# A change to a kernel

A Trainium2 kernel in raw Bass. Each change is traced through the code before it is run; then its result is given, and at the end why.

## The inputs

From the reference program:

~~~python
D_MODEL = 1024
BATCH = 1
SEQ = 1024
DEPTH = 1
N_META = 16
RMS_EPS = 1e-6
MASK_VALUE = -1e30
LB_FLOOR = 1e-30
S5_WIDTH = D_MODEL // 4
S5_GROUP_CH = 16
S5_GROUPS = S5_WIDTH // S5_GROUP_CH
S5_STATE = 64
S5_DT_MIN = 1e-3
S5_DT_MAX = 1e-1
HGRN_WIDTH = D_MODEL // 4
HGRN_HEADS = 4
HGRN_HEAD_DIM = HGRN_WIDTH // HGRN_HEADS
HGRN_CHUNK = 64
ATTN_WIDTH = D_MODEL // 2
ATTN_HEADS = 4
ATTN_V_DIM = ATTN_WIDTH // ATTN_HEADS
ATTN_QK_DIM = ATTN_V_DIM // 2
ATTN_BLOCK = 128
ROPE_THETA = 10000.0
MIX_WIDTH = S5_WIDTH + HGRN_WIDTH + ATTN_WIDTH
IN_SECTION_WIDTHS = (S5_WIDTH, HGRN_WIDTH, HGRN_WIDTH, HGRN_WIDTH, HGRN_WIDTH, ATTN_WIDTH, ATTN_WIDTH, ATTN_WIDTH)
IN_WIDTH = sum(IN_SECTION_WIDTHS)
MOE_GROUPS = 4
MOE_EXPERTS_PER_GROUP = 4
MOE_EXPERTS = MOE_GROUPS * MOE_EXPERTS_PER_GROUP
MOE_TOP_K = 2
MOE_FF = 512
kernel_name = 'hymba_s5_hgrn2_diffattn_hmoe'
~~~

The reference program's inputs, by name, type and shape:

~~~text
x: float32 [1, 1024, 1024]
meta_tokens: float32 [16, 1024]
norm_mix_g: float32 [1, 1024]
w_in: float32 [1, 1024, 2816]
s5_lambda_re: float32 [1, 16, 64]
s5_lambda_im: float32 [1, 16, 64]
s5_log_dt: float32 [1, 16]
s5_b_re: float32 [1, 16, 64, 16]
s5_b_im: float32 [1, 16, 64, 16]
s5_c_re: float32 [1, 16, 16, 64]
s5_c_im: float32 [1, 16, 16, 64]
s5_d: float32 [1, 256]
s5_w_glu: float32 [1, 256, 512]
hgrn_lower_bounds: float32 [1, 256]
hgrn_norm_g: float32 [1, 64]
diff_lambda_q1: float32 [1, 64]
diff_lambda_k1: float32 [1, 64]
diff_lambda_q2: float32 [1, 64]
diff_lambda_k2: float32 [1, 64]
diff_subln_g: float32 [1, 128]
w_out: float32 [1, 1024, 1024]
norm_ffn_g: float32 [1, 1024]
moe_w_group: float32 [1, 1024, 4]
moe_b_group: float32 [1, 4]
moe_w_expert: float32 [1, 1024, 16]
moe_b_expert: float32 [1, 16]
moe_w_gate: float32 [1, 16, 1024, 512]
moe_w_up: float32 [1, 16, 1024, 512]
moe_w_down: float32 [1, 16, 512, 1024]
final_norm_g: float32 [1024]
~~~

## The kernel

This version passes the check below. Parts that the changes do not touch are left out, as marked.

~~~python
from contextlib import ExitStack
import numpy as np
import concourse.bass as bass
from concourse import mybir
F32 = mybir.dt.float32
F32R = mybir.dt.float32r
BF16 = mybir.dt.bfloat16
I32 = mybir.dt.int32
ACT = mybir.ActivationFunctionType
ALU = mybir.AluOpType
AX = mybir.AxisListType
P = 128
D = 1024
KD = D // P
META = 16
X = 1024
L = META + X
NT = X // P
EPS = 1e-6
# ... lines 20 to 28 left out
NG, NPG, NE, FF = 4, 4, 16, 512
SLOTS = X * 2
NB = (SLOTS + NE * (P - 1)) // P
LEAST = SLOTS // P
NB += NB % 2
C_ID, C_MASK, C_TRI, C_ONES, C_HM = 0, 128, 256, 384, 512
# ... lines 35 to 39 left out
P_GMIX, P_S5, P_D, P_LB, P_LAM = 0, 8, 56, 58, 60
# ... lines 41 to 45 left out
RING = 4
# ... lines 47 to 85 left out
def build(nc, a, out):
    ctx = ExitStack()
    with ctx:
        def sem(name):
            return ctx.enter_context(nc.semaphore(name))
        con = ctx.enter_context(nc.sbuf_tensor("con", [P, C_END], F32))
        par = ctx.enter_context(nc.sbuf_tensor("par", [P, P_END], F32))
        sml = ctx.enter_context(nc.sbuf_tensor("sml", [P, 604], F32))
# ... lines 94 to 101 left out
        ps = ctx.enter_context(nc.psum_tensor("ps", [P, 8, 512], F32))
# ... lines 103 to 110 left out
        ident = con[:, C_ID:C_ID + P]
# ... lines 112 to 168 left out
        def pool_project(pool, link):
            for h in range(2 * NS):
                pool_lower(pool, h)
                if h == 4:
                    pool.wait_ge(up_stored, 32)
                    nc.gpsimd.memset(TO, 0.0).then_inc(pool_filled, 1)
                if h == 17:
# ... lines 176 to 178 left out
                    nc.gpsimd.memset(RM[:, META::HC], 0.0).then_inc(pool_filled, 1)
                    nc.gpsimd.memset(QE0, 0.0).then_inc(pool_filled, 1)
        def slot_of(h):
            return 3 if h == 3 else (h - (h > 3)) % 3
        def pool_lower(pool, h):
            i = slot_of(h)
            pool.wait_ge(whi_ready, h + 1)
            nc.gpsimd.tensor_tensor(WLO[i], RAW[i], WHI[i].bitcast(F32), ALU.subtract).then_inc(wlo_ready, 1)
# ... lines 187 to 198 left out
        def sp_project(sp):
            for t in range(9):
# ... lines 201 to 205 left out
                if t == 0:
                    sp.dma_start(GAIN, a["norm_mix_g"].to_broadcast([P, D])).then_inc(params_loaded, 16)
# ... lines 208 to 219 left out
            sp.dma_start(GN, a["hgrn_norm_g"].to_broadcast([P, 64])).then_inc(params_loaded, 16)
# ... lines 221 to 246 left out
        def act_higher(act, h):
            i = slot_of(h)
            act.wait_ge(raw_loaded[i], 16 * sum(slot_of(x) == i for x in range(h + 1)))
            nc.scalar.copy(WHI[i], RAW[i]).then_inc(whi_ready, 1)
# ... lines 251 to 331 left out
        def dve_norm(dve, link, t):
            R = rows(t)
            dve.wait_ge(ssq_ready, t + 1)
            nc.vector.tensor_scalar(VAR[0:R, t:t + 1], SSQ[0:R, t:t + 1], 1.0 / D, EPS, ALU.mult, ALU.add).then_inc(var_ready, 1)
# ... lines 336 to 338 left out
        def dve_lower(dve, t):
            lo, hi = cols(t)
            for j in range(2):
                dve.wait_ge(xhi_ready, 2 * t + j + 1)
                nc.vector.tensor_tensor(XLO[:, 4 * j:4 * j + 4, lo:hi], ps[:, 6 + j, 0:4 * (hi - lo)].rearrange("p (k t) -> p k t", k=4),
                                        XHI[:, 4 * j:4 * j + 4, lo:hi].bitcast(F32), ALU.subtract).then_inc(xlo_ready, 1)
# ... lines 345 to 484 left out
        def take(*shape):
            nonlocal oS
            v = view(oS, *shape)
            oS += int(np.prod(shape))
            return v
# ... lines 490 to 520 left out
        pool_filled, to_loaded, up_stored, us_loaded = sem("pool_filled"), sem("to_loaded"), sem("up_stored"), sem("us_loaded")
# ... lines 522 to 524 left out
        late_loaded = sem("late_loaded")
# ... lines 526 to 536 left out
        def sp_s5_toeplitz(sp):
            sp.wait_ge(pool_filled, 1)
# ... lines 539 to 564 left out
        def act_s5_y(act, b):
# ... lines 566 to 568 left out
            nc.scalar.copy(YO[:, 4 * (b % 2):4 * (b % 2) + 4, :], ps[:, 6 + b % 2, :].rearrange("p (g n) -> p g n", g=4)).then_inc(y_copied, 1)
# ... lines 570 to 639 left out
        def dve_s5_maps(dve, link):
# ... lines 641 to 663 left out
            tt(GB, G3, H3, ALU.subtract).then_inc(g_ready, 1)
# ... lines 665 to 841 left out
        def sp_hgrn(sp):
            sp.dma_start(GS, a["subln_g"].to_broadcast([P, P])).then_inc(gains_loaded, 16)
# ... lines 844 to 852 left out
            sp.dma_start(WGLU, a["w_glu"].rearrange("(k p) n -> p k n", p=P)).then_inc(late_loaded, 16)
# ... lines 854 to 862 left out
        def pool_hgrn(pool, link):
            pool.wait_ge(proj_done, NJ)
            nc.gpsimd.memset(QE1, 0.0).then_inc(pool_filled, 1)
# ... lines 866 to 932 left out
        def act_outputs(act, hp):
            for h in range(2):
                act.wait_ge(o_done, 8 * hp + 7 + h)
                nc.scalar.copy(OH[:, :, P * hp + 64 * h:P * hp + 64 * h + 64], ps[:, 4 + h, :].rearrange("p (t v) -> p t v", t=NT)).then_inc(o_copied, 1)
# ... lines 937 to 942 left out
        def act_turned_outputs(act, hp):
            for h in range(2):
                act.wait_ge(ot_done, 2 * hp + h + 1)
                nc.scalar.copy(mix(2 + hp)[:, 512 * h:512 * h + 512], ps[:, 6 + h, :]).then_inc(hgrn_done, 1)
        def dve_hgrn_bounds(dve, link):
            tt, ts = nc.vector.tensor_tensor, nc.vector.tensor_scalar
            lb = par[:, P_LB:P_LB + 2]
            tt(LBD, lb, lb, ALU.subtract).then_inc(lb_dve, 1)
# ... lines 951 to 957 left out
        def dve_gates(dve, link):
# ... lines 959 to 975 left out
            dve.wait_ge(pool_filled, 2)
# ... lines 977 to 980 left out
        def dve_hgrn_first(dve, link):
# ... lines 982 to 992 left out
            dve.wait_ge(pool_filled, 3)
# ... lines 994 to 998 left out
        def dve_hgrn(dve, link):
            tt, ts, stt = nc.vector.tensor_tensor, nc.vector.tensor_scalar, nc.vector.scalar_tensor_tensor
            dve.wait_ge(proj_done, NJ)
            dve.wait_ge(pool_filled, 4)
# ... lines 1003 to 1048 left out
        def dve_gated_outputs(dve, link, hp):
# ... lines 1050 to 1053 left out
            ts(OMS[hp], OMS[hp], 1.0 / 64, EPS, ALU.mult, ALU.add).then_inc(oms_ready, 1)
# ... lines 1055 to 1069 left out
        def dve_level_step(dve, u, k):
# ... lines 1071 to 1097 left out
            tt(de[:, :, h:], cu[:, :, h:], ref, ALU.subtract).then_inc(d_ready, 1)
# ... lines 1099 to 1156 left out
        def pe_glu(pe, n):
            m, h = (2, 3, 0, 1)[n // 2], n % 2
            if n == 0:
                pe.wait_ge(late_loaded, 16)
# ... lines 1161 to 1170 left out
        def scores(pe, j):
# ... lines 1172 to 1177 left out
            for q_, lv in enumerate(LEVELS):
# ... lines 1179 to 1222 left out
        PR_ = [take(2, L) for _ in range(2)]
        AT = [take(9, P) for _ in range(2)]
        OA = take(2, 512)
        OSQA = take(512)
        assert oS <= oC + 2 * KD * FF
# ... lines 1228 to 1234 stand in the diff
        NMX, SUM, R0, R1, RW = (sml[:, 390 + 4 * i:394 + 4 * i] for i in range(5))
        ASS, HALF, ARS = sml[:, 412:416], sml[:, 416:420], sml[:, 420:424]
        SS2, VA2, SD2, RS2 = (sml[:, 8 * i:8 * i + 8] for i in range(4))
        BR = sml[:, 430:450]
        H1 = view(oV, NT, D)
        xn_d = nc.dram_tensor("xn_d", (X, D), F32, kind="Internal").ap()
        h1_d = nc.dram_tensor("h1_d", (X + P, D), F32, kind="Internal").ap()
        prd_ready, lam_sum, lame_ready, nlam_ready = (
            sem(n) for n in ("prd_ready", "lam_sum", "lame_ready", "nlam_ready"))
        qk_done, max_ready, exp_done, a_ready, ring_ready, ring_free = (
            sem(n) for n in ("qk_done", "max_ready", "exp_done", "a_ready", "ring_ready", "ring_free"))
        asq_ready, ams_ready, oa_ready = sem("asq_ready"), sem("ams_ready"), sem("oa_ready")
        ffn_loaded, xb_loaded = sem("ffn_loaded"), [sem("xb_loaded0"), sem("xb_loaded1")]
        out_done, h1_ready, ss2_ready, va2_ready, sd2_ready, rs2_ready, xn2_ready = (
            sem(n) for n in ("out_done", "h1_ready", "ss2_ready", "va2_ready", "sd2_ready", "rs2_ready", "xn2_ready"))
        xn2_stored, h1_stored = [sem("xn2_stored0"), sem("xn2_stored1")], [sem("h1_stored0"), sem("h1_stored1")]
        NJOB = 4 * NT
        NSTEP = NJOB + 9
        def tile_of(p):
            return NT - 1 - p
        def groups(i):
# ... lines 1256 to 1262 stand in the diff
            ring += [("o", n, None) for n in range(NJOB) if step_of("o", n) == step]
# ... lines 1264 to 1270 stand in the diff
            sp.dma_start(WO, a["w_out"].rearrange("(k p) n -> p k n", p=P)).then_inc(late_loaded, 16)
            sp.wait_ge(s5_done, 4)
            sp.dma_start(GF, a["norm_ffn_g"].to_broadcast([P, D])).then_inc(ffn_loaded, 16)
            sp.dma_start(WRT, a["w_router"].rearrange("(k p) n -> p k n", p=P)).then_inc(ffn_loaded, 16)
            sp.dma_start(BR, a["b_router"].to_broadcast([P, 20])).then_inc(ffn_loaded, 16)
# ... lines 1276 to 1278 left out
            for p in range(NT):
                rows_ = slice(P * tile_of(p), P * tile_of(p) + P)
                if p == NT - 1:
                    sp.wait_ge(ring_free, mix_at[NT - 1])
                    for i, w in enumerate(("w_gate", "w_up")):
                        sp.dma_start(WGU[:, 0:KD, i], a[w][0].rearrange("(k p) n -> p k n", p=P)).then_inc(first_loaded, 16)
                sp.wait_ge(h1_ready, p + 1)
                sp.dma_start(h1_d[rows_, :], H1R[:, p % 2]).then_inc(h1_stored[p % 2], 16)
                sp.wait_ge(xn2_ready, p + 1)
                sp.dma_start(xn_d[rows_, :], XN2[:, p % 2]).then_inc(xn2_stored[p % 2], 16)
                if p + 2 < NT:
                    sp.wait_ge(h1_stored[p % 2], 16 * (p // 2 + 1))
                    sp.wait_ge(ring_free, xt_at[p])
                    sp_residual(sp, p + 2)
        def sp_residual(sp, p):
            sp.dma_start(H1R[:, p % 2], a["x"][P * tile_of(p):P * tile_of(p) + P, :]).then_inc(xb_loaded[p % 2], 16)
        def pool_attention(pool, link):
            link(nc.gpsimd.memset(HALF, -0.5))
# ... lines 1297 to 1303 stand in the diff
                    link(nc.gpsimd.tensor_tensor(ARS, ASS, HALF, ALU.pow))
                    o = OA[:, p % 2].rearrange("p (h v) -> p h v", h=4)
                    link(nc.gpsimd.tensor_tensor(o, o, ARS.unsqueeze(2).to_broadcast([P, 4, P]), ALU.mult))
                    nc.gpsimd.tensor_tensor(o, o, GS8.unsqueeze(1).to_broadcast([P, 4, P]), ALU.mult).then_inc(oa_ready, 1)
                if p >= 1:
                    s = slice(tile_of(p - 1), tile_of(p - 1) + 1)
                    pool.wait_ge(ss2_ready, p)
                    link(nc.gpsimd.tensor_scalar(VA2[:, s], SS2[:, s], 1.0 / D, EPS, ALU.mult, ALU.add))
                    nc.gpsimd.tensor_tensor(RS2[:, s], VA2[:, s], HALF[:, 0:1], ALU.pow).then_inc(rs2_ready, 1)
        def dve_lambda(dve, link):
            dve.wait_ge(lame_ready, 1)
            link(nc.vector.tensor_tensor(NLAM, LAME[:, 1:2], LAME[:, 0:1], ALU.subtract))
# ... lines 1316 to 1342 left out
        def dve_maximum(dve, n, c):
# ... lines 1344 to 1346 left out
            nc.vector.tensor_reduce(NMX[:, 2 * (n % 2) + c:2 * (n % 2) + c + 1], logits(c)[:, KEY0:KEY0 + keys_of(n)], AX.X, ALU.max,
                                    negate=True).then_inc(max_ready, 1)
        def dve_combine(dve, link, j):
# ... lines 1350 to 1353 left out
            if j >= 2:
                dve.wait_ge(ring_free, out_at[j - 2])
# ... lines 1356 to 1359 left out
        def dve_means(dve, link, p):
# ... lines 1361 to 1364 left out
            nc.vector.tensor_scalar(ASS, ASS, 1.0 / P, EPS, ALU.mult, ALU.add).then_inc(ams_ready, 1)
        def dve_residual(dve, p):
            dve.wait_ge(out_done, p + 1)
            dve.wait_ge(xb_loaded[p % 2], 16 * (p // 2 + 1))
# ... lines 1369 to 1372 left out
        def dve_normed(dve, p):
# ... lines 1374 to 1379 left out
            nc.vector.scalar_tensor_tensor(XN2[:, p % 2], H1R[:, p % 2], RS2[:, tile_of(p):tile_of(p) + 1], GF, ALU.mult, ALU.mult).then_inc(xn2_ready, 1)
        def act_attention(act, link):
# ... lines 1382 to 1384 left out
            for n in range(NSTEP):
                if n < NJOB:
                    nk = keys_of(n)
                    while r < len(ring) and ring[r][0] == "t" and step_of(*ring[r][:2]) <= n:
                        act_ring(act, link, r)
                        r += 1
                    for c in range(2):
                        act.wait_ge(max_ready, 2 * n + c + 1)
                        if n >= 2:
                            act.wait_ge(a_ready, n - 1)
                            act.wait_ge(ring_ready, at_ready[n - 2])
# ... lines 1396 to 1401 left out
                while r < len(ring) and step_of(*ring[r][:2]) <= n:
# ... lines 1403 to 1406 left out
            assert r == len(ring)
        def act_square(act, p):
# ... lines 1409 to 1411 left out
            nc.scalar.activation(XN2[:, p % 2], H1R[:, p % 2], ACT.Square,
                                 accum_out=SS2[:, tile_of(p):tile_of(p) + 1]).then_inc(ss2_ready, 1)
        def act_ring(act, link, r):
            kind, n, g = ring[r]
# ... lines 1416 to 1418 left out
            if kind == "t":
                x = [v for v in g if v != "meta"]
                ins = None
                if x:
                    ins = nc.scalar.copy(AT[n % 2][:, x[0]:x[-1] + 1], b[:, 0:P * len(x)].rearrange("p (k q) -> p k q", q=P))
                if "meta" in g:
                    ins = nc.scalar.copy(AT[n % 2][0:META, 8], b[0:META, P * len(x):P * len(x) + P])
                ins.then_inc(ring_free, 1)
            elif kind == "o":
                p, h = n // 4, n % 4
                if h == 0 and p >= 2:
                    act.wait_ge(ring_ready, mix_at[p - 2])
                f(OA[:, p % 2, P * h:P * h + P], b[:, 0:P], ACT.Identity, scale=R1[:, 2 * (n % 2):2 * (n % 2) + 1]).then_inc(ring_free, 1)
                if h == 3:
                    act.wait_ge(ring_free, r + 1)
                    if p:
                        act.wait_ge(ams_ready, p)
                    f(OSQA, OA[:, p % 2], ACT.Square).then_inc(asq_ready, 1)
            elif kind == "m":
                t = tile_of(n)
# ... lines 1439 to 1444 stand in the diff
            for n in range(4, 8):
                pe_glu(pe, n)
            pe.wait_ge(o_copied, 4)
            pe_logits(pe, 0)
# ... lines 1449 to 1455 left out
            for n in range(NSTEP):
                if 0 < n < NJOB:
                    pe_logits(pe, n)
                while r < len(ring) and step_of(*ring[r][:2]) <= n:
# ... lines 1460 to 1481 left out
        def pe_ring(pe, r):
            kind, n, g = ring[r]
            if r >= 2:
                pe.wait_ge(ring_free, r - 1)
            b = slot(r)
            if kind == "t":
                pe.wait_ge(a_ready, n + 1)
                A = PR_[n % 2][:, 0]
                for j, v in enumerate(g):
                    if v == "meta":
                        mm = nc.tensor.transpose(b[0:META, P * j:P * j + P], A[:, 0:META], ident)
                    else:
                        mm = nc.tensor.transpose(b[:, P * j:P * j + P], A[:, META + P * v:META + P * v + P], ident)
            elif kind == "o":
                h = n % 4
                pe.wait_ge(ring_free, at_ready[n])
# ... lines 1498 to 1501 left out
            elif kind == "m":
                pe.wait_ge(oa_ready, n + 1)
                for j, h in enumerate(g):
                    mm = nc.tensor.transpose(b[:, P * j:P * j + P], OA[:, n % 2, P * h:P * h + P], ident)
            elif kind == "x":
# ... lines 1507 to 1517 stand in the diff
            if q == 0:
                pe.wait_ge(late_loaded, 32)
                if p:
                    pe.wait_ge(h1_ready, p)
            if q == 2:
                pe.wait_ge(ring_free, mix_at[p])
            for k in range(4 * late, 4 * late + 4):
                mm = nc.tensor.matmul(ps[:, 2 + 3 * h, :], mix(k)[:, P * t:P * t + P], WO[:, k, 512 * h:512 * h + 512],
                                      start=(k == 0), stop=(k == KD - 1))
# ... lines 1527 to 1529 left out
        LG = take(NT, 20)
        GM, GX, GS_, GP = take(NT), take(NT, 4), take(NT), take(NT)
        OHG, VAL, MX = take(NT, 4), take(NT, 4), take(NT)
        IG, M1, O1, M2, O2, E2 = take(NT, 4), take(NT), take(NT, 4), take(NT), take(NT, 4), take(NT)
        EXO = take(NT, 4, 4)
        OK1, OK2 = take(NT, NE), take(NT, NE)
        RK, CNT, BLK, BASE, BCMP = take(NT, NE), take(NE), take(NE), take(NE), take(NE, 8)
        SLF, BLKF, REM, HOT = take(2, NT), take(2, NT), take(2, NT), take(2 * NT, NB)
        HOTR = take(NT, P).rearrange("p a b -> p (a b)").bitcast(BF16).rearrange("p (n r) -> p n r", r=P)
        HOTB = take(2 * NT, NB).rearrange("p a b -> p (a b)").bitcast(BF16).rearrange("p (n i b) -> p n i b", i=2, b=NB)
        OKB = take(NT, NE // 2).rearrange("p a b -> p (a b)").bitcast(BF16).rearrange("p (t e) -> p t e", t=NT)
        BEFORE, ALL = (take(P // 2).bitcast(BF16) for _ in range(2))
        HOTW = take(2 * NT, 2 * NB).rearrange("p a b -> p (a b)").bitcast(BF16).rearrange("p (n i b) -> p n i b", i=4, b=NB)
        WPART = take(3, NT).rearrange("p a b -> p (a b)").bitcast(BF16).rearrange("p (i n) -> p i n", i=3)
        WREST, IXT, FREE = take(2 * NT), take(NB), take(NB)
        CB, ECMP, EBF, IXF = take(NE), take(NB, NE), take(NB), take(NB)
        NEW, OLD, RUN, PRV, BUF, NHALF, NPR = take(NB), take(NB), take(NB), take(NB), take(NB), take(1), take(1)
        PCMP = take(NB // 2)
        assert oS <= NT * D
# ... lines 1549 to 1563 left out
        def pe_route(pe):
# ... lines 1565 to 1570 left out
            for t in range(NT - 1):
                mm = nc.tensor.matmul(ps[:, 0, NE * (t + 1):P].rearrange("p (t e) -> p t e", e=NE), ALL,
                                      OKB[:, t].unsqueeze(1).to_broadcast([P, NT - 1 - t, NE]), start=False, stop=(t == NT - 2),
# ... lines 1574 to 1586 left out
        def dve_route(dve, link):
# ... lines 1588 to 1601 left out
            dve.wait_ge(ring_free, len(ring))
# ... lines 1603 to 1606 left out
            tt(GX, gl, b4(GM), ALU.subtract).then_inc(rt_gap, 1)
# ... lines 1608 to 1612 left out
            tt(E2, M2, M1, ALU.subtract).then_inc(rt_gap, 1)
# ... lines 1614 to 1642 left out
            for k in range(2):
                tt(HOTR[:, NT * k:NT * k + NT], fl[0][:, NT * k:NT * k + NT].to_broadcast([P, NT, P]),
                   IOTAP.unsqueeze(1).to_broadcast([P, NT, P]), ALU.is_equal).then_inc(slot_hot_ready, 1)
# ... lines 1646 to 1720 left out
        def take_split(n):
            nonlocal oS
            v = split[:, oS - NT * D:oS - NT * D + n]
            oS += n
            return v
        XH, XL = (take_split(2 * D).rearrange("p (b k q) -> p b k q", b=2, k=KD) for _ in range(2))
        HH, HLO = (take_split(FF).rearrange("p (k q) -> p k q", k=FF // P) for _ in range(2))
        WH, WL = ([take_split(D) for _ in range(RING)] for _ in range(2))
        SG, HE = take(FF), take(FF)
        XG = con[:, C_COS:C_COS + 2 * D].rearrange("p (b n) -> p b n", b=2)
        YE = par[:, P_B1:P_END]
        assert oS <= oC
        GFN = view(oC, D)
        NOUT = 3
        OUTB = view(oC + D, NOUT, D)
        OHT = xsplit[:, oC + 6 * D - O_X:oC + 8 * D - O_X].rearrange("p (b t q) -> p b t q", b=2, q=P)
        SQF = view(oC + 8 * D, D)
# ... lines 1738 to 1741 left out
        xgt_ready, xh_ready, xl_ready, sg_ready, he_ready, het_ready, hh_ready, hl_ready, ye_copied = (
            sem(n) for n in ("xgt_ready", "xh_ready", "xl_ready", "sg_ready", "he_ready", "het_ready", "hh_ready",
                             "hl_ready", "ye_copied"))
        wh_ready, wl_dve, wl_pool, chunk_used = sem("wh_ready"), sem("wl_dve"), sem("wl_pool"), sem("chunk_used")
        ix_seen, act_seen = sem("ix_seen"), sem("act_seen")
        ye_stored = sem("ye_stored")
        def chunks(last_block):
            return ([] if last_block else [("gu", k) for k in range(KD)]) + [("down", k) for k in range(FF // P)]
        def raw(kind, k, q):
            if isinstance(q, int):
                return WGU[:, q * KD + k].rearrange("p i n -> p (i n)")
            if kind == "gu":
                return WGU[:, bass.ds(q * KD + k, 1)].rearrange("p a i n -> p (a i n)")
            return WDN[:, bass.ds(q * (FF // P) + k, 1)].rearrange("p a n -> p (a n)")
        def by_dve(c0, place):
            return c0 // RING * (RING - 1) + place // RING * (RING - 1) + place % RING
        USED0 = 5
        def gu_used(b):
            return USED0 + KD if isinstance(b, int) and b == 0 else 12 * b + (USED0 + KD - FF // P)
        def down_used(b, last_block):
            return 12 * b + (USED0 + KD + FF // P + (0 if last_block else KD))
        def counts(b, place):
            if b is None:
                return place, by_dve(0, place), place // RING
            return b * 12 + (KD + place), b * 9 + by_dve(KD, place), b * 3 + (KD // RING + place // RING)
        def blocks(eng, body):
            for par in range(2):
                body(0, par, True, False)
            eng.wait_ge(tables_ready, 1)
            pairs = eng.value_load(npair[0:1, 0:1], min_val=0, max_val=(NB - LEAST) // 2) + LEAST // 2
            with eng.Fori(1, pairs - 1) as j:
                for par in range(2):
                    body(j, par, False, False)
            for par in range(2):
                body(pairs - 1, par, False, True)
# ... lines 1777 to 1782 stand in the diff
                for i, w in enumerate(("w_gate", "w_up")):
                    sp.dma_start(WGU[:, KD + 4 * half:KD + 4 * half + 4, i],
                                 a[w][1, 512 * half:512 * half + 512].rearrange("(k p) n -> p k n", p=P)).then_inc(w_loads[half], 16)
            for i in range(2):
                sp.wait_ge(xn2_stored[i], 16 * NT // 2)
                sp.wait_ge(h1_stored[i], 16 * NT // 2)
            sp.wait_ge(ring_free, xt_at[NT - 1])
            sp.wait_ge(first_loaded, 32)
            sp.dma_start(WDN[:, 0:FF // P], a["w_down"][0].rearrange("(k p) n -> p k n", p=P)).then_inc(first_loaded, 16)
            sp.wait_ge(xg_loaded[0], 16)
            sp.dma_start(WDN[:, FF // P:2 * FF // P], a["w_down"][1].rearrange("(k p) n -> p k n", p=P)).then_inc(wdn_loaded, 16)
            sp.wait_ge(first_loaded, 48)
            sp.wait_ge(tables_ready, 1)
            def body(j, par, first, last):
                b = 2 * j + par
                e, q, new, free, free_second, free_down = (sp.value_load(tab[0:1, bass.ds(b, 1)], min_val=0, max_val=hi)
                                   for tab, hi in ((eblk, NE - 1), (ebuf, 1), (enew, 1), (efree, 12 * NB), (efree2, 12 * NB), (edown, 12 * NB + 12)))
                for half in range(2):
                    sp.wait_ge(w_loads[half], 32 * b + 32)
                    sp.wait_ge(chunk_used, (free, free_second)[half])
                    for i, w in enumerate(("w_gate", "w_up")):
                        sp.dma_start(WGU[:, bass.ds(q * KD + 4 * half, 4), i],
                                     a[w][bass.ds(e, 1), 512 * half:512 * half + 512].rearrange("a (k p) n -> p (a k) n", p=P),
                                     cond=new).then_inc(w_loads[half], 16)
                sp.wait_ge(wdn_loaded, 16 * b + 16)
                sp.wait_ge(chunk_used, free_down)
                sp.dma_start(WDN[:, bass.ds(q * (FF // P), FF // P)], a["w_down"][bass.ds(e, 1)].rearrange("a (k p) n -> p (a k) n", p=P),
                             cond=new).then_inc(wdn_loaded, 16)
            return blocks(sp, body)
        def buffer_of(eng, b):
            return eng.value_load(ebuf[0:1, bass.ds(b, 1)], min_val=0, max_val=1)
        def buffers(eng, b, par, last):
            q = buffer_of(eng, b)
            return q, (buffer_of(eng, b + 1) if has(par, last, 1) else None)
        def pool_experts(pool):
            for t in range(2):
                pool.wait_ge(xn2_stored[t], 16 * NT // 2)
            def gather(b, par):
# ... lines 1821 to 1824 left out
                pool.indirect_dma_start(XG[:, par], None, xn_d, bass.IndirectOffsetOnAxis(ap=ixc[:, par:par + 1], axis=0)).then_inc(xg_loaded[par], 16)
# ... lines 1826 to 1832 left out
            def lower(b, place, kind, k, q):
                pool.wait_ge(wh_ready, counts(b, place)[0] + 1)
                pool.sem_inc(ix_seen, 1)
                nc.gpsimd.tensor_tensor(WL[place % RING], raw(kind, k, q), WH[place % RING].bitcast(F32), ALU.subtract).then_inc(wl_pool, 1)
            lower(None, RING - 1, "gu", RING - 1, 0)
# ... lines 1838 to 1842 left out
            def body(j, par, first, last):
                b = 2 * j + par
                q, q_next = buffers(pool, b, par, last)
                if par and last:
                    columns(b, par, True)
                if has(par, last, 2):
                    pool.wait_ge(xgt_ready, 2 * b + 2)
                    gather(b + 2, par)
                for place, (kind, k) in enumerate(chunks(not has(par, last, 1))):
                    if place % RING == RING - 1:
                        lower(b, place, kind, k, q_next if kind == "gu" else q)
                    if place == RING - 1 and not (par and last):
                        if not first:
                            pool.wait_ge(ye_stored, 16 * b - 16)
                        columns(b, par, False)
                    if place == 2 * RING - 1 and (par or not first):
                        pool.wait_ge(ye_copied, 2 * b)
                        pool.sem_inc(ix_seen, 1)
                        pool.indirect_dma_start(h1_d, bass.IndirectOffsetOnAxis(ap=sixc[:, 1 - par:2 - par], axis=0), YE, None,
                                                compute_op=ALU.add).then_inc(ye_stored, 16)
            return blocks(pool, body)
        def pe_experts(pe):
            def turn_x(j, par):
                pe.wait_ge(xg_loaded[par], 16 * (j + 1))
                for h in range(2):
                    for k in range(4):
                        mm = nc.tensor.transpose(ps[:, 6 + h, P * k:P * k + P], XG[:, par, P * (4 * h + k):P * (4 * h + k) + P], ident)
                    mm.then_inc(xgt_ready, 1)
            def product(b, place, k, n, hi, lo, bank):
                c, dve_parts, pool_parts = counts(b, place)
                first_rows = b is None and k == 0
                passes = ((hi, WH), (lo, WH), (hi, WL))
                if first_rows:
                    passes = ((hi, WH), (hi, WL), (lo, WH))
                pe.wait_ge(wh_ready, c + 1)
                for p_, (x, w) in enumerate(passes):
                    if w is WL:
                        if place % RING == RING - 1:
                            pe.wait_ge(wl_pool, pool_parts + 1)
                        else:
                            pe.wait_ge(wl_dve, dve_parts + 1)
                    elif p_ == 2:
                        pe.wait_ge(xl_ready, 2)
                    for h in range(2):
                        mm = nc.tensor.matmul(ps[:, bank + h, :], x, w[place % RING][:, 512 * h:512 * h + 512],
                                              start=(k == 0 and p_ == 0), stop=(k == n - 1 and p_ == 2))
                mm.then_inc(chunk_used, 1)
            def gate_up(b, par, turn):
# ... lines 1891 to 1893 left out
                else:
                    pe.wait_ge(xl_ready, 2 * b + 2)
                for k in range(KD):
                    product(turn, k, k, KD, XH[:, par, k], XL[:, par, k], 2 * par)
            pe.wait_ge(slots_ready, 1)
            pe.sem_inc(chunk_used, USED0)
            turn_x(0, 0)
# ... lines 1901 to 1913 stand in the diff
                if has(par, last, 2):
                    turn_x(j + 1, par)
                if (par or not first) and not (par and last):
# ... lines 1917 to 1923 stand in the diff
                c = counts(b, place)[0]
                if b is not None or place >= RING:
                    act.wait_ge(chunk_used, c + (USED0 - RING + 1))
                    act.sem_inc(act_seen, 1)
                nc.scalar.copy(WH[place % RING], raw(kind, k, q)).then_inc(wh_ready, 1)
            def copy_x(b, par):
                for h in range(2):
                    act.wait_ge(xgt_ready, 2 * b + 1 + h)
                    nc.scalar.copy(XH[:, par, 4 * h:4 * h + 4], ps[:, 6 + h, :].rearrange("p (k q) -> p k q", k=4)).then_inc(xh_ready, 1)
# ... lines 1933 to 1937 left out
            for k in range(RING):
# ... lines 1939 to 1941 left out
            for k in range(RING, KD):
# ... lines 1943 to 1946 left out
            def body(j, par, first, last):
                b = 2 * j + par
                q, q_next = buffers(act, b, par, last)
                for place, (kind, k) in enumerate(chunks(not has(par, last, 1))):
                    if kind == "gu" and k % 4 == 0:
                        act.wait_ge(w_loads[k // 4], 32 * b + 96)
                        act.sem_inc(act_seen, 1)
                    if (kind, k) == ("down", 0):
# ... lines 1955 to 1963 stand in the diff
                    copy_x(b + 2, par)
            pairs = blocks(act, body)
            nc.scalar.activation(SD2[:, 0:1], con[:, C_ONES:C_ONES + 1], ACT.Sqrt).then_inc(sd2_ready, 1)
            act.wait_ge(chunk_used, down_used(2 * pairs - 1, True))
            for h in range(2):
                nc.scalar.activation(XH[:, 1, 4 * h:4 * h + 4].rearrange("p k q -> p (k q)"), ps[:, h, :], ACT.Identity,
                                     scale=wcol[:, 1:2]).then_inc(sg_ready, 1)
        def dve_weights_lower(dve, b, place, kind, k, q):
            dve.wait_ge(wh_ready, counts(b, place)[0] + 1)
            nc.vector.tensor_tensor(WL[place % RING], raw(kind, k, q), WH[place % RING].bitcast(F32), ALU.subtract).then_inc(wl_dve, 1)
        def dve_rows_lower(dve, b, par):
            for h in range(2):
                dve.wait_ge(xh_ready, 2 * b + 1 + h)
                x = slice(4 * h, 4 * h + 4)
                nc.vector.tensor_tensor(XL[:, par, x], ps[:, 6 + h, :].rearrange("p (k q) -> p k q", k=4), XH[:, par, x].bitcast(F32),
                                        ALU.subtract).then_inc(xl_ready, 1)
        def dve_experts(dve, link):
            def lower(b, place, kind, k, q):
                dve_weights_lower(dve, b, place, kind, k, q)
            def x_lower(b, par):
                dve_rows_lower(dve, b, par)
# ... lines 1985 to 1990 stand in the diff
                if not b_is_first:
                    dve.wait_ge(ye_stored, 16 * b)
                for h in range(2):
                    nc.vector.tensor_scalar(YE[:, 512 * h:512 * h + 512], ps[:, 4 + h, :], wcol[:, par:par + 1], None, ALU.mult).then_inc(ye_copied, 1)
            def flat(v, par, h):
                return v[:, par, 4 * h:4 * h + 4].rearrange("p k q -> p (k q)")
            def output_lower(par, h):
                nc.vector.scalar_tensor_tensor(flat(XL, par, h), ps[:, h if par else 4 + h, :], wcol[:, par:par + 1], flat(XH, par, h).bitcast(F32),
                                               ALU.mult, ALU.subtract).then_inc(ye_copied, 1)
            def split_outputs_of(b, par):
                dve.wait_ge(chunk_used, down_used(b, False))
                dve.wait_ge(wcol_ready, b + 1)
                for h in range(2):
                    link(nc.vector.tensor_scalar(flat(XH, par, h), ps[:, 4 + h, :], wcol[:, par:par + 1], None, ALU.mult))
                    output_lower(par, h)
            def tokens_of_slots(b):
                dve.wait_ge(wcol_ready, b + 1)
                for k in range(2):
                    link(nc.vector.tensor_scalar(tok8[:, k], con[:, C_128J:C_128J + NT], -1.0, tokc[:, k:k + 1], ALU.mult, ALU.add))
                    nc.vector.tensor_tensor(OHT[:, k], IOTAS.unsqueeze(1).to_broadcast([P, NT, P]), tok8[:, k].unsqueeze(2).to_broadcast([P, NT, P]),
                                            ALU.is_equal).then_inc(slot_rows_ready, 1)
            dve_slot_hot(dve, link)
            for k in range(RING, KD):
                if k % RING < RING - 1:
                    lower(None, k, "gu", k, 0)
            hidden(0, 0)
            x_lower(1, 1)
            dve_slot_tables(dve, link)
            def body(j, par, first, last):
# ... lines 2020 to 2034 stand in the diff
                    x_lower(b + 2, par)
                if par and last:
                    tokens_of_slots(b)
            pairs = blocks(dve, body)
            for h in range(2):
                dve.wait_ge(sg_ready, 2 * pairs + (1 + h))
                output_lower(1, h)
        y_added, ob_ready = sem("y_added"), sem("ob_ready")
        out_stored = [sem(f"out_stored{i}") for i in range(NOUT)]
# ... lines 2044 to 2053 stand in the diff
            for i in range(NOUT):
                sp.wait_ge(out_stored[i], 16 * len(range(i, NT, NOUT)))
        def pe_final(pe, pairs):
            def terms(t, k):
                for h in range(2):
                    for v in (XH, XL):
                        mm = nc.tensor.matmul(ps[:, bank(t) + h, :], OHT[:, k, t], v[:, k, 4 * h:4 * h + 4].rearrange("p k q -> p (k q)"),
                                              start=(k == 0 and v is XH), stop=(k == 1 and v is XL))
                return mm
            pe.wait_ge(slot_rows_ready, 2)
            pe.wait_ge(ye_copied, 4 * pairs - 2)
            for t in range(3):
                terms(t, 0)
            pe.wait_ge(ye_copied, 4 * pairs)
# ... lines 2068 to 2071 left out
                terms(t, 1).then_inc(delta_ready, 1)
        def act_final(act):
            for t in range(NT):
                act.wait_ge(y_added, t + 1)
                nc.scalar.activation(SQF, H1[:, t], ACT.Square, accum_out=SS2[:, t:t + 1]).then_inc(ss2_ready, 1)
# ... lines 2077 to 2091 stand in the diff
                        dve.wait_ge(out_stored[s % NOUT], 16 * (s // NOUT))
                    nc.vector.scalar_tensor_tensor(OUTB[:, s % NOUT], H1[:, s], RS2[:, s:s + 1], GFN, ALU.mult, ALU.mult).then_inc(ob_ready, 1)
        def sp_rest(sp):
            sp_hgrn(sp)
# ... lines 2096 to 2142 left out
def layout(inputs):
    g = {k: np.asarray(v) for k, v in inputs.items()}
    par = np.zeros((P, P_END), np.float32)
    par[:, P_GMIX:P_GMIX + 8] = g["norm_ffn_g"].reshape(8, P).T
    for j, name in enumerate(("s5_lambda_re", "s5_lambda_im")):
        par[:, P_S5 + 16 * j:P_S5 + 16 * j + 16] = np.concatenate([g[name][0].T] * 2)
    par[:, P_S5 + 32:P_S5 + 48] = g["s5_log_dt"][0][None, :]
    par[:, P_D:P_D + 2] = g["s5_d"].reshape(2, P).T
    par[:, P_LB:P_LB + 2] = g["hgrn_lower_bounds"].reshape(2, P).T
    for j, name in enumerate(("diff_lambda_q1", "diff_lambda_k1", "diff_lambda_q2", "diff_lambda_k2")):
        par[0:64, P_LAM + j] = g[name][0]
    b = [g["s5_b_re"][0].transpose(1, 0, 2).reshape(64, 256), g["s5_b_im"][0].transpose(1, 0, 2).reshape(64, 256)]
# ... lines 2155 to 2161 stand in the diff
        "hgrn_norm_g": g["hgrn_norm_g"], "subln_g": g["diff_subln_g"], "norm_ffn_g": g["norm_ffn_g"],
        "final_norm_g": g["final_norm_g"][None], "w_router": router,
        "b_router": np.concatenate([g["moe_b_group"], g["moe_b_expert"]], axis=1),
        "w_gate": g["moe_w_gate"][0], "w_up": g["moe_w_up"][0], "w_down": g["moe_w_down"][0],
    }
def kernel(**inputs):
# ... lines 2168 to 2170 left out
    arrays = {f"in_{k}": np.ascontiguousarray(v) for k, v in layout(inputs).items()}
    a = {k[3:]: nc.dram_tensor(k, v.shape, mybir.dt.from_np(v.dtype), kind="ExternalInput").ap() for k, v in arrays.items()}
    out = nc.dram_tensor("out", (X, D), F32, kind="ExternalOutput").ap()
    build(nc, a, out)
    r = run_bass_kernel_spmd(nc, [arrays], core_ids=[0])
    return np.asarray(r.results[0]["out"]).reshape(1, X, D)
~~~

## The check

Each version is built for the chip and then run in the instruction-level simulator with its race detector on. The run must end, and the outputs must be finite and agree with the reference within bounds. A version can fail by a data race, a semaphore race, a deadlock, NaN or inf, wrong values, a read of memory that it has not written, or a refusal by the build. The simulator fills memory that was never written with NaN and refuses most reads of bytes that still belong to an earlier tile.

## Change 1, to the kernel above

~~~diff
--- before.py
+++ after.py
@@ -1228,7 +1228,8 @@
         oS = oC + 2 * KD * FF
         WO = take(KD, 1024)
         XN2, H1R, XT2 = take(2, D), take(2, D), take(2, KD, P)
-        GF, WRT, LGR = take(D), take(KD, 20), take(NT, 20)
+        GF, WRT, LGR = take(D), take(KD, 32), take(NT, 20)
+        RPART, FOLD = take(P), take(32)
         assert oS <= MEM
         MASKB, IDENTB = (con[:, C_MASK + 64 * i:C_MASK + 64 * i + 64].bitcast(BF16) for i in range(2))
         PRD, LAME, NLAM, GS8 = sml[:, 380:382], sml[:, 382:384], sml[:, 384:385], sml[:, 104:232]
@@ -1256,7 +1257,7 @@
             x = list(range(i + 1)) + ["meta"]
             return [x[b:b + 4] for b in range(0, i + 2, 4)]
         def step_of(kind, n):
-            return n + {"t": 1, "o": 2}[kind] if kind in "to" else 4 * n + {"m": 7, "x": 13 - 2 * (n == NT - 1), "r": 14 - 2 * (n == NT - 1)}[kind]
+            return n + {"t": 1, "o": 2}[kind] if kind in "to" else 4 * n + {"m": 7, "x": 13 - 2 * (n == NT - 1), "r": 14 - 2 * (n == NT - 1), "s": 15 - 3 * (n == NT - 1)}[kind]
         ring = []
         for step in range(NSTEP):
             ring += [("t", n, g) for n in range(NJOB) if step_of("t", n) == step for g in groups(tile_of(n // 4))]
@@ -1264,7 +1265,8 @@
             ring += [("m", p, g) for p in range(NT) if step_of("m", p) == step for g in ((0, 1, 2, 3),)]
             ring += [("x", p, g) for p in range(NT) if step_of("x", p) == step for g in ((0, 1, 2, 3), (4, 5, 6, 7))]
             ring += [("r", p, None) for p in range(NT) if step_of("r", p) == step]
-        at_ready, out_at, mix_at, xt_at = ({n: r + 1 for r, (kind, n, g) in enumerate(ring) if kind == k} for k in "tomx")
+            ring += [("s", p, None) for p in range(NT) if step_of("s", p) == step]
+        at_ready, out_at, mix_at, xt_at, part_at = ({n: r + 1 for r, (kind, n, g) in enumerate(ring) if kind == k} for k in "tomxr")
         def sp_attention(sp):
             sp.wait_ge(o_done, 16)
             sp.wait_ge(glu_done, 8)
@@ -1297,7 +1299,10 @@
             pool.wait_ge(gains_loaded, 32)
             link(nc.gpsimd.tensor_scalar(GS8, GS8, 1.0 - LAM_INIT, None, ALU.mult))
             pool.wait_ge(ffn_loaded, 48)
-            nc.gpsimd.tensor_tensor(WRT, WRT, par[:, P_GMIX:P_GMIX + KD].unsqueeze(2).to_broadcast([P, KD, 20]), ALU.mult).then_inc(pool_filled, 1)
+            nc.gpsimd.tensor_tensor(WRT, WRT, par[:, P_GMIX:P_GMIX + KD].unsqueeze(2).to_broadcast([P, KD, 32]), ALU.mult).then_inc(pool_filled, 1)
+            link(nc.gpsimd.tensor_tensor(FOLD, ident[:, 0:32], ident[:, 32:64], ALU.add))
+            link(nc.gpsimd.tensor_tensor(FOLD, FOLD, ident[:, 64:96], ALU.add))
+            nc.gpsimd.tensor_tensor(FOLD, FOLD, ident[:, 96:128], ALU.add).then_inc(pool_filled, 1)
             for p in range(NT + 1):
                 if p < NT:
                     pool.wait_ge(ams_ready, p + 1)
@@ -1439,6 +1444,8 @@
                 nc.scalar.copy(AQ[:, :, P * t:P * t + P], b.rearrange("p (h q) -> p h q", h=4)).then_inc(ring_free, 1)
             elif kind == "x":
                 nc.scalar.copy(XT2[:, n % 2, g[0]:g[-1] + 1], b[:, 0:P * len(g)].rearrange("p (k q) -> p k q", q=P)).then_inc(ring_free, 1)
+            elif kind == "r":
+                nc.scalar.copy(RPART, b[:, 0:P]).then_inc(ring_free, 1)
             else:
                 nc.scalar.copy(LGR[:, tile_of(n)], b[:, 0:20]).then_inc(ring_free, 1)
         def pe_attention(pe):
@@ -1507,11 +1514,16 @@
                 pe.wait_ge(h1_ready, n + 1)
                 for j, k in enumerate(g):
                     mm = nc.tensor.transpose(b[:, P * j:P * j + P], H1R[:, n % 2, P * k:P * k + P], ident)
-            else:
+            elif kind == "r":
                 pe.wait_ge(ring_free, xt_at[n])
                 pe.wait_ge(pool_filled, 5)
                 for k in range(KD):
-                    mm = nc.tensor.matmul(b[:, 0:20], XT2[:, n % 2, k], WRT[:, k], start=(k == 0), stop=(k == KD - 1))
+                    j = k % 4
+                    mm = nc.tensor.matmul(b[32 * j:32 * j + 32, 0:P], WRT[:, k], XT2[:, n % 2, k], start=(k < 4), stop=(k >= 4))
+            else:
+                pe.wait_ge(ring_free, part_at[n])
+                pe.wait_ge(pool_filled, 6)
+                mm = nc.tensor.matmul(b[:, 0:20], RPART, FOLD[:, 0:20], start=True, stop=True)
             mm.then_inc(ring_ready, 1)
         def pe_out_quarter(pe, p, q):
             t, h, late = tile_of(p), q % 2, q // 2
@@ -1777,6 +1789,8 @@
             return pairs
         def has(par, last, ahead):
             return not last or par + ahead < 2
+        def hidden_split(last_block):
+            return (XH[:, 1, 0:FF // P], XL[:, 1, 0:FF // P]) if last_block else (HH, HLO)
         def sp_experts(sp):
             sp.wait_ge(out_done, NT)
             for half in range(2):
@@ -1901,13 +1915,16 @@
             gate_up(0, 0, None)
             turn_x(0, 1)
             pe_slot_weights(pe)
-            def body(j, par, first, last):
-                b = 2 * j + par
+            def turn_hidden(b, last_block):
                 pe.wait_ge(he_ready, b + 1)
-                pe.wait_ge(xl_ready, 2 * b + (4 if has(par, last, 1) else 2))
+                pe.wait_ge(xl_ready, 2 * b + (2 if last_block else 4))
                 for k in range(FF // P):
                     mm = nc.tensor.transpose(ps[:, 6, P * k:P * k + P], HE[:, P * k:P * k + P], ident)
                 mm.then_inc(het_ready, 1)
+            def body(j, par, first, last):
+                b = 2 * j + par
+                if not (par and last):
+                    turn_hidden(b, False)
                 if has(par, last, 1):
                     gate_up(b + 1, 1 - par, b)
                 pe.wait_ge(hl_ready, b + 1)
@@ -1917,7 +1934,9 @@
                     pe.wait_ge(ye_copied, 2 * b)
                 for place, (kind, k) in enumerate(chunks(not has(par, last, 1))):
                     if kind == "down":
-                        product(b, place, k, FF // P, HH[:, k], HLO[:, k], 0 if par and last else 4)
+                        if last and not par and k == FF // P - 1:
+                            turn_hidden(b + 1, True)
+                        product(b, place, k, FF // P, *(v[:, k] for v in hidden_split(par and last)), 0 if par and last else 4)
             return blocks(pe, body)
         def act_experts(act):
             def higher(b, place, kind, k, q):
@@ -1955,9 +1974,9 @@
                         act.wait_ge(wdn_loaded, 16 * b + 32)
                         act.sem_inc(act_seen, 1)
                     higher(b, place, kind, k, q_next if kind == "gu" else q)
-                    if place == RING - 1:
+                    if place == (RING - 2 if par and last else RING - 1):
                         act.wait_ge(het_ready, b + 1)
-                        nc.scalar.copy(HH, ps[:, 6, :].rearrange("p (k q) -> p k q", k=4)).then_inc(hh_ready, 1)
+                        nc.scalar.copy(hidden_split(par and last)[0], ps[:, 6, :].rearrange("p (k q) -> p k q", k=4)).then_inc(hh_ready, 1)
                 if has(par, last, 1):
                     silu(b + 1, 1 - par)
                 if has(par, last, 2):
@@ -1985,6 +2004,10 @@
             def hidden(b, par):
                 dve.wait_ge(sg_ready, b + 1)
                 nc.vector.tensor_tensor(HE, SG, ps[:, 2 * par + 1, :], ALU.mult).then_inc(he_ready, 1)
+            def hidden_lower(b, last_block):
+                h, lo = hidden_split(last_block)
+                dve.wait_ge(hh_ready, b + 1)
+                nc.vector.tensor_tensor(lo, ps[:, 6, :].rearrange("p (k q) -> p k q", k=4), h.bitcast(F32), ALU.subtract).then_inc(hl_ready, 1)
             def outputs_of(b, par, b_is_first):
                 dve.wait_ge(chunk_used, down_used(b, False))
                 dve.wait_ge(wcol_ready, b + 1)
@@ -2020,15 +2043,17 @@
                 b = 2 * j + par
                 q, q_next = buffers(dve, b, par, last)
                 for place, (kind, k) in enumerate(chunks(not has(par, last, 1))):
+                    if place == RING - 2 and par and last:
+                        hidden_lower(b, True)
                     if place % RING < RING - 1:
                         lower(b, place, kind, k, q_next if kind == "gu" else q)
                     if place == RING - 1:
-                        if (par or not first) and not (par and last):
-                            outputs_of(b - 1, 1 - par, first)
-                        dve.wait_ge(hh_ready, b + 1)
-                        nc.vector.tensor_tensor(HLO, ps[:, 6, :].rearrange("p (k q) -> p k q", k=4), HH.bitcast(F32), ALU.subtract).then_inc(hl_ready, 1)
                         if par and last:
                             split_outputs_of(b - 1, 0)
+                        else:
+                            if par or not first:
+                                outputs_of(b - 1, 1 - par, first)
+                            hidden_lower(b, False)
                 if has(par, last, 1):
                     hidden(b + 1, 1 - par)
                 if has(par, last, 2):
@@ -2044,10 +2069,11 @@
         def bank(t):
             return (2, 6, 4)[t % 3]
         def sp_final(sp, pairs):
-            sp.wait_ge(ye_stored, 32 * pairs - 32)
-            sp.dma_start(H1, h1_d[0:X].rearrange("(t p) d -> p t d", p=P)).then_inc(late_loaded, 16)
             sp.wait_ge(he_ready, 2 * pairs)
             sp.dma_start(GFN, a["final_norm_g"].to_broadcast([P, D])).then_inc(late_loaded, 16)
+            sp.wait_ge(ye_stored, 32 * pairs - 32)
+            for i in range(2):
+                sp.dma_start(H1[:, 4 * i:4 * i + 4], h1_d[512 * i:512 * i + 512].rearrange("(t p) d -> p t d", p=P)).then_inc(xb_loaded[i], 16)
             for t in range(NT):
                 sp.wait_ge(ob_ready, t + 1)
                 sp.dma_start(out[P * t:P * t + P, :], OUTB[:, t % NOUT]).then_inc(out_stored[t % NOUT], 16)
@@ -2077,15 +2103,19 @@
                 act.wait_ge(va2_ready, t + 1)
                 nc.scalar.activation(SD2[:, t:t + 1], VA2[:, t:t + 1], ACT.Sqrt).then_inc(sd2_ready, 1)
         def dve_final(dve, link):
-            dve.wait_ge(late_loaded, 64)
             for t in range(NT + 1):
+                if t >= 1:
+                    dve.wait_ge(ss2_ready, NT + t)
+                    nc.vector.tensor_scalar(VA2[:, t - 1:t], SS2[:, t - 1:t], 1.0 / D, EPS, ALU.mult, ALU.add).then_inc(va2_ready, 1)
                 if t < NT:
+                    if t % 4 == 0:
+                        dve.wait_ge(xb_loaded[t // 4], 16 * (NT // 2 + 1))
                     dve.wait_ge(delta_ready, t + 1)
                     nc.vector.tensor_tensor(H1[:, t], ps[:, bank(t):bank(t) + 2, :].rearrange("p b n -> p (b n)"), H1[:, t], ALU.add).then_inc(y_added, 1)
                 if t >= 1:
                     s = t - 1
-                    dve.wait_ge(ss2_ready, NT + s + 1)
-                    nc.vector.tensor_scalar(VA2[:, s:s + 1], SS2[:, s:s + 1], 1.0 / D, EPS, ALU.mult, ALU.add).then_inc(va2_ready, 1)
+                    if s == 0:
+                        dve.wait_ge(late_loaded, 48)
                     dve.wait_ge(sd2_ready, s + 2)
                     link(nc.vector.reciprocal(RS2[:, s:s + 1], SD2[:, s:s + 1]))
                     if s >= NOUT:
@@ -2155,7 +2185,7 @@
     c = [g["s5_c_re"][0].transpose(2, 0, 1).reshape(64, 256), g["s5_c_im"][0].transpose(2, 0, 1).reshape(64, 256)]
     par[:, P_B1:P_B1 + 256], par[:, P_B2:P_B2 + 256] = np.concatenate(b), np.concatenate(b[::-1])
     par[:, P_C1:P_C1 + 256], par[:, P_C2:P_C2 + 256] = np.concatenate(c), np.concatenate(c[::-1])
-    router = np.concatenate([g["moe_w_group"][0], g["moe_w_expert"][0]], axis=1)
+    router = np.concatenate([g["moe_w_group"][0], g["moe_w_expert"][0], np.zeros((D, 12), np.float32)], axis=1)
     return {
         "consts": constants(), "params": par, "norm_mix_g": g["norm_mix_g"].reshape(1, D), "x": g["x"][0], "meta_tokens": g["meta_tokens"],
         "w_in": g["w_in"][0], "w_glu": g["s5_w_glu"][0], "w_out": g["w_out"][0],
~~~

### Trace

1. Hunks in order.
- WRT widens to [KD, 32]; RPART (128 words) and FOLD (32 words) are added after LGR.
- `step_of` gains "s"; `ring` gains "s" entries; `part_at` holds the positions of "r".
- Pool: WRT multiply over 32 columns, then FOLD built in three adds; `pool_filled` gets one more increment.
- ACT: "r" copies to RPART, "s" to LGR.
- PE: "r" writes four 32-partition strips, "s" multiplies RPART by FOLD.
- Experts: the last block's hidden split moves from HH/HLO to XH/XL[:, 1, 0:4], and its transposes move before the previous block's last down product. ACT and DVE places follow.
- Final: GFN is loaded first, H1 in two halves on `xb_loaded`; the VA2 step moves ahead of the add.
- Host: router padded with 12 zero columns.

2. Router algebra. `matmul(b[32*j:32*j+32, 0:P], WRT[:, k], XT2[:, n % 2, k], ...)` has stationary [128, 32] and moving [128, 128], giving 32 logits by 128 tokens. With j = k % 4, k = 0 and 4 share strip 0, and k = 3 and 7 share strip 3. FOLD[p, c] is ident[p, c] + ident[p, c+32] + ident[p, c+64] + ident[p, c+96], which is 1 where p % 32 == c. RPART.T @ FOLD[:, 0:20] is therefore [tokens, 20], the sum of the strips. The layout matches what LGR held.

3. Do four open groups in one bank destroy each other's written bits? Starts are on k = 0..3, each in its own quadrant. The Trainium skill's PSUM page clears bits per bank and written quadrant, so k = 1's start leaves quadrant 0 alone. k = 4..7 find their bits set and add. Strip starts 0/32/64/96 are legal column tiles, and different column tiles may write one bank. All 128 partitions by 128 columns are written before `nc.scalar.copy(RPART, b[:, 0:P])`. Padded columns give finite zeros.

4. Ring order. For n = 0: x 13, r 14, s 15. For n = 6: r 38, s 39. For n = 7: x 39, r 40, s 40, with NSTEP = 41, so step 40 runs. In step 40 "r" is appended before "s", so `part_at[7]` is the entry just ahead. PE waits for its copy; ACT's copy needs only `ring_ready` from the r matmuls. No cycle. `assert r == len(ring)` holds.

5. RPART is single. ACT writes r(n+1) only after that entry's ring_ready, which PE raises after s(n), since step 4n+18 follows 4n+15 (for n = 6, 40 follows 39). Matmuls complete in order. The wait itself before ACT's copy is in left-out lines 1416 to 1418. XT2: r(5) at step 34 precedes x(7) at 39. Reuse is ordered.

6. `pool_filled`: TO 1, RM 2, QE0 3, QE1 4, WRT 5, FOLD 6, and the waits 2, 3, 4 agree. Pool adds form a chain on FOLD, each intermediate one through `link`, and the third add reads what the second produced after its link. Every operand is SBUF. PE waits 6. Later uses in left-out lines are not visible.

7. Space grows 96 + 128 + 32 = 256 words, 1 KiB. From WO's end the region is 2048 * 3 + 1024 + 256 + 160 + 128 + 32 = 7744 words. MEM is left out, so the total cannot be formed. WDN's place is also not printed. Its first-half load waits for XN2/H1R stores, and its second half for `xg_loaded[0]`, after routing; that fits the tail being dead by then.

8. Last hidden block, with L = 2*pairs-1. PE in body L-1, before down k = 3, runs `turn_hidden(b + 1, True)`, waiting he_ready L+1. DVE raises it at the end of body L-1, after lowers up to place 10. ACT's silu follows `higher` at place 11, which waits chunk_used c+2, the product four back: place 7, already issued. Place 10 needs product place 6. None needs down 3. Pool's place 11 lower needs only wh_ready. Is there a cycle? None is found.

9. ACT in block L: place 0, 1, 2 wait for downs 0, 1, 2 of L-1, all ahead of the transposes; then `place == (RING - 2 ...)` waits het_ready L+1; then place 3 waits down 3, which PE issues after the transposes. DVE: lowers 0, 1, then `hidden_lower(b, True)`, lower 2, split outputs at place 3. PE's first product of L waits hl_ready L+1, which depends on none of L's products. The sequence advances.

10. Bank 6 before the early transposes: PE already passed `pe.wait_ge(hl_ready, b + 1)` for L-1, so ACT and DVE have read it. xl_ready 2L+2 covers the x rows of L. The open accumulation lies in banks 4 and 5, untouched. HE: DVE's write for L follows hh_ready of L-1, hence the earlier transposes.

11. XH/XL[:, 1, 0:4] reuse. Last readers are gate_up(L) on PE and x_lower(L) on DVE. he_ready L+1 follows sg_ready and the gate products; het_ready carries that to ACT. `split_outputs_of(b - 1, 0)` touches half 0 only. ACT's final write into XH[:, 1] waits `down_used(2 * pairs - 1, True)` = 12L+17; increments are 5 + 8 + 12L + 4 = 12L+17, so the down products have read it. `output_lower(1, h)` comes after sg_ready 2*pairs+1+h. XL is ordered too. Shapes [P, 4, 128] agree, and the starred call fills hi, lo, bank in position.

12. Final loads. xb_loaded[i] reaches 4 * 16 = 64 in attention, all awaited; the half load brings 80 = 16 * (8/2 + 1). Half 0 holds t 0..3, half 1 holds t 4..7, matching `t // 4`. late_loaded: WGLU 16, WO 32, GFN 48, and `dve.wait_ge(late_loaded, 48)` precedes the first GFN read.

13. GFN now starts before ye_stored. Could a weight load still write those bytes? ACT at L-1 waits w_loads 32(L-1)+96 = 32L+64, equal to 32 initial plus 32 for each body through L. All gate/up loads landed before the last gate products, hence before he_ready. The raw readers finished as well.

14. VA2 reorder. At t = 1 DVE waits ss2_ready 9, raised by ACT after y_added 1, already given. ACT then waits va2_ready 1, raised next. At t = 8 it needs 16, after y_added 8. Sqrt t-1 needs sd2_ready t+1, with one prior increment from the experts. No loop of waits.

15. Forecast: no fault is found. The riskiest new access is ACT's hidden copy into XH[:, 1, 0:4], closed by `act.wait_ge(het_ready, b + 1)` together with `pe.wait_ge(he_ready, b + 1)`. What remains uncertain is unseen: the MEM limit, WDN's address and any later use of pool_filled. A pass is expected.

Verdict before the run: it passes the check (chance of passing: 84 in 100).

### Result

The version passed the check. It also gave the right result on a Trainium2 chip.

## Why change 1 passed

A near version failed with a data race:

~~~text
RaceCondition: Single-core race (core 0)
WRITE(split) without proper synchronization with prior op READ(split) which is PE instruction #5564, but this WRITE is only synchronized with PE instructions through #5558.
Prior Instruction I-11499 :  PE Matmult out=[dt.float32@ps_set+2560:[[4096, 128], [1, 512]]] in=[dt.float32r@split_set+12800:[[13312, 128], [1, 512]], dt.float32r@split_set+4480:[[13312, 128], [1, 128]]] start_tensor_calc=False stop_tensor_calc=True tile_size=(128, 128) tile_position=(0, 0)  update:S[chunk_used]++1
[cut]
~~~

From that version to this one (the hunks that bear on the fault; one other is left out):

~~~diff
--- before.py
+++ after.py
@@ -1790,4 +1790,6 @@
         def has(par, last, ahead):
             return not last or par + ahead < 2
+        def hidden_split(last_block):
+            return (XH[:, 1, 0:FF // P], XL[:, 1, 0:FF // P]) if last_block else (HH, HLO)
         def sp_experts(sp):
             sp.wait_ge(out_done, NT)
@@ -1935,5 +1937,5 @@
                         if last and not par and k == FF // P - 1:
                             turn_hidden(b + 1, True)
-                        product(b, place, k, FF // P, HH[:, k], HLO[:, k], 0 if par and last else 4)
+                        product(b, place, k, FF // P, *(v[:, k] for v in hidden_split(par and last)), 0 if par and last else 4)
             return blocks(pe, body)
         def act_experts(act):
@@ -1975,5 +1977,5 @@
                     if place == (RING - 2 if par and last else RING - 1):
                         act.wait_ge(het_ready, b + 1)
-                        nc.scalar.copy(HH, ps[:, 6, :].rearrange("p (k q) -> p k q", k=4)).then_inc(hh_ready, 1)
+                        nc.scalar.copy(hidden_split(par and last)[0], ps[:, 6, :].rearrange("p (k q) -> p k q", k=4)).then_inc(hh_ready, 1)
                 if has(par, last, 1):
                     silu(b + 1, 1 - par)
@@ -2003,7 +2005,8 @@
                 dve.wait_ge(sg_ready, b + 1)
                 nc.vector.tensor_tensor(HE, SG, ps[:, 2 * par + 1, :], ALU.mult).then_inc(he_ready, 1)
-            def hidden_lower(b):
+            def hidden_lower(b, last_block):
+                h, lo = hidden_split(last_block)
                 dve.wait_ge(hh_ready, b + 1)
-                nc.vector.tensor_tensor(HLO, ps[:, 6, :].rearrange("p (k q) -> p k q", k=4), HH.bitcast(F32), ALU.subtract).then_inc(hl_ready, 1)
+                nc.vector.tensor_tensor(lo, ps[:, 6, :].rearrange("p (k q) -> p k q", k=4), h.bitcast(F32), ALU.subtract).then_inc(hl_ready, 1)
             def outputs_of(b, par, b_is_first):
                 dve.wait_ge(chunk_used, down_used(b, False))
@@ -2042,5 +2045,5 @@
                 for place, (kind, k) in enumerate(chunks(not has(par, last, 1))):
                     if place == RING - 2 and par and last:
-                        hidden_lower(b)
+                        hidden_lower(b, True)
                     if place % RING < RING - 1:
                         lower(b, place, kind, k, q_next if kind == "gu" else q)
~~~

The delicate place is `turn_hidden(b + 1, True)`. PE now issues the last block's transposes before the previous block's final down product, so `het_ready` no longer shows that this product has read its hidden rows. The line that keeps it right is `return (XH[:, 1, 0:FF // P], XL[:, 1, 0:FF // P]) if last_block else (HH, HLO)`. The last block's copy lands in rows whose readers, the gate products and `x_lower`, finished before `het_ready`.

The near version copied into `HH`. Its message names a PE read at `split_set+4480`. By the `take_split` order, `HH` starts at 4096, so 4480 is `HH[:, 3]`. The moving operand at 12800 is the second half of `WL[3]`, and 2560 in `ps` is bank 5. With stop set and `chunk_used` updated, this is the last matmul of down k = 3 in bank pair 4.

The gap from #5558 to #5564 is six, the matmuls of one product. So #5558 is likely the last transpose, and the writer, which the message does not name, is likely ACT's copy. `HLO` had the same exposure, not run.

The deciding rule comes from the message and the code: a write must be ordered after completion of the earlier read.

The trace in hindsight. The forecast was right. Step 11 decided it: it lists the last readers of XH/XL[:, 1, 0:4] and carries their completion through `he_ready` and `het_ready` to ACT; step 15 names that access as the riskiest. The trace never says that `HH[:, 3]` is still being read by the pending down product, which is why the new target is needed. Steps 4, 8, 9, 11, 12, 13 and 14 recount correctly. Step 7 rested partly on a guess about WDN's unseen address, and steps 5 and 6 on left-out lines. The result settles the doubts about MEM, WDN's place and later `pool_filled` waits for this build.

To carry over. When transposes that signal a buffer's rewrite are moved ahead of a product still reading that buffer, check that the signal covers that read, or that the rewrite targets other bytes whose readers finished before it.
